# A change to a kernel

A Trainium2 kernel in Tile for eight cores. Each change is traced through the code before it is run; then its result is given, and at the end why.

## The inputs

From the reference program:

~~~python
D_MODEL = 1024
BATCH = 1
SEQ = 2048
DEPTH = 2
HEAD_DIM = 64
ATTN_WIDTH = D_MODEL
N_Q_HEADS = ATTN_WIDTH // HEAD_DIM
N_KV_HEADS = N_Q_HEADS // 4
Q_PER_KV = N_Q_HEADS // N_KV_HEADS
KV_WIDTH = N_KV_HEADS * HEAD_DIM
WINDOW = 128
ATTN_BLOCK = 128
D_INNER = D_MODEL
SSM_HEAD_DIM = 64
N_SSM_HEADS = D_INNER // SSM_HEAD_DIM
N_SSM_GROUPS = 2
SSM_HEADS_PER_GROUP = N_SSM_HEADS // N_SSM_GROUPS
D_STATE = 128
CONV_WIDTH = 4
CHUNK = 128
CONV_CH = D_INNER + 2 * N_SSM_GROUPS * D_STATE
MIX_WIDTH = ATTN_WIDTH + D_INNER
IN_SPLITS = tuple(int(s) for s in np.cumsum([ATTN_WIDTH, KV_WIDTH, KV_WIDTH, ATTN_WIDTH, D_INNER, CONV_CH]))
IN_WIDTH = IN_SPLITS[-1] + N_SSM_HEADS
DEEPNORM_ALPHA = (2.0 * DEPTH) ** 0.25
DEEPNORM_BETA = (8.0 * DEPTH) ** -0.25
LN_EPS = 1e-5
RMS_EPS = 1e-5
kernel_name = "hybrid_swa_sink_ssd_deepnorm"
_drawn_inputs = setup_float32
def setup_float32(seed: int = 0) -> dict:
    key = jax.random.key(0)
    ks = jax.random.split(key, 12)
    f32 = jnp.float32
    x = jax.random.normal(ks[0], (BATCH, SEQ, D_MODEL), f32)
    w_in = jax.random.normal(ks[1], (DEPTH, D_MODEL, IN_WIDTH), f32) * D_MODEL ** -0.5
    conv_w = jax.random.normal(ks[2], (DEPTH, CONV_WIDTH, CONV_CH), f32) * CONV_WIDTH ** -0.5
    conv_b = jax.random.normal(ks[3], (DEPTH, CONV_CH), f32) * 0.02
    dt0 = jnp.exp(jax.random.uniform(ks[4], (DEPTH, N_SSM_HEADS), f32) * (jnp.log(0.1) - jnp.log(0.001)) + jnp.log(0.001))
    dt_bias = dt0 + jnp.log(-jnp.expm1(-dt0))
    a_log = jnp.log(jax.random.uniform(ks[5], (DEPTH, N_SSM_HEADS), f32, 1.0, 16.0))
    d_skip = 1.0 + 0.1 * jax.random.normal(ks[6], (DEPTH, N_SSM_HEADS), f32)
    ssm_norm_w = 1.0 + 0.02 * jax.random.normal(ks[7], (DEPTH, D_INNER), f32)
    sinks = jax.random.normal(ks[8], (DEPTH, N_Q_HEADS), f32)
    w_out = jax.random.normal(ks[9], (DEPTH, MIX_WIDTH, D_MODEL), f32) * (MIX_WIDTH ** -0.5 * DEEPNORM_BETA)
    ln_g = 1.0 + 0.02 * jax.random.normal(ks[10], (DEPTH, D_MODEL), f32)
    ln_b = 0.02 * jax.random.normal(ks[11], (DEPTH, D_MODEL), f32)
    return {"x": x, "w_in": w_in, "conv_w": conv_w, "conv_b": conv_b, "dt_bias": dt_bias,
            "a_log": a_log, "d_skip": d_skip, "ssm_norm_w": ssm_norm_w, "sinks": sinks,
            "w_out": w_out, "ln_g": ln_g, "ln_b": ln_b}
def setup_float32(seed=0):
    import zlib
    import numpy as np
    out = dict(_drawn_inputs(seed))
    spreads = {}
    factors = {'conv_b': 5.864, 'ssm_norm_w': 8.0, 'sinks': 67.087}
    for name, (base, spread) in spreads.items():
        noise = np.random.default_rng([zlib.crc32(name.encode()), seed]).standard_normal(out[name].shape)
        drawn = base * np.exp(spread * noise) if base else spread * noise
        out[name] = __import__('jax').numpy.asarray(drawn.astype(out[name].dtype))
    for name, factor in factors.items():
        out[name] = (out[name] * factor).astype(out[name].dtype)
    return out
def setup_inputs():
    return {k: jnp.asarray(v).astype(jnp.bfloat16) for k, v in setup_float32(0).items()}
~~~

## The kernel

This version passes the check below. Parts that the changes do not touch are left out, as marked.

~~~python
import numpy as np
import ml_dtypes
import concourse.bass as bass
import concourse.tile as tile
from concourse import mybir
from concourse.libnrt import PhysicalAddress, get_dma_mask_from_physical, logical_to_physical_core_id
F32 = mybir.dt.float32
BF16 = mybir.dt.bfloat16
U8 = mybir.dt.uint8
ALU = mybir.AluOpType
ACTF = mybir.ActivationFunctionType
AX = mybir.AxisListType
GROUPS = [list(range(8))]
ALPHA = (2.0 * 2) ** 0.25
NBUF = 8
MANUAL = {mybir.EngineType.PE, mybir.EngineType.DVE}
def input_shard_spec():
    return {}
def _constants():
    p = np.arange(128)
    bf = ml_dtypes.bfloat16
    r, c = p[:, None], p[None, :]
    le = (r <= c).astype(np.float32)
    gt = (r > c).astype(np.float32)
    cbf = np.zeros((128, 512), bf)
    cbf[:, 0:128] = np.eye(128).astype(bf)
    cbf[:, 128:256] = le.astype(bf)
    cbf[:, 256:384] = gt.astype(bf)
    mask = np.broadcast_to((c <= r)[:, None, :], (128, 2, 128)).astype(np.uint8).reshape(128, 256)
    cbf[:, 384:512] = np.ascontiguousarray(mask).view(bf)
    cf = np.concatenate([((r - c) % 128).astype(np.float32), le, gt, np.ones((128, 128), np.float32)], 1)
    core = np.zeros((8, 128, 8), np.float32)
    for k in range(8):
        core[k, :, 0] = 0.0 if k == 0 else 1.0
        core[k, :, 4] = 1.0e30 if k == 0 else 0.0
        for t in range(3):
            if k > 0:
                core[k, 3 * (k - 1) + t, 1 + t] = 1.0
    return {"cbf": cbf, "cf": cf, "core": core}
def kernel(tc, ins, outs):
    nc = tc.nc
    V, S, G, T, SY = nc.vector, nc.scalar, nc.gpsimd, nc.tensor, nc.sync
    cons = {k: nc.inline_tensor(v, name="c_" + k) for k, v in _constants().items()}
    x, w_in, w_out = ins["x"], ins["w_in"], ins["w_out"]
    out = outs[0]
    from contextlib import ExitStack
    with ExitStack() as st:
        cp = st.enter_context(tc.sbuf_pool(name="const", bufs=1))
        wp = st.enter_context(tc.sbuf_pool(name="wts", bufs=NBUF))
        lp = st.enter_context(tc.sbuf_pool(name="layer", bufs=1))
# ... lines 51 to 53 left out
        ptp = st.enter_context(tc.psum_pool(name="ptp", bufs=2))
        pid_s = SY.partition_id()
        pid_g = G.partition_id()
        def mm_tile():
            return pmm.tile([128, 512], F32, name="mm", tag="mm")
        def s_tile(i):
            return psS.tile([128, 512], F32, name=f"S{i % 2}", tag=f"S{i % 2}")
        def tp_tile():
            return ptp.tile([128, 1024], BF16, name="tp", tag="tp")
        xtok = [lp.tile([128, 1024], BF16, name=f"xtok{b}", tag=f"xtok{b}") for b in range(2)]
        cbf = cp.tile([128, 512], BF16, name="cbf")
        S.dma_start(out=cbf[:], in_=cons["cbf"][:, :])
        cf = cp.tile([128, 512], F32, name="cf")
        dist = cf[:, 0:128]
        ident, le_b, gt_b = cbf[:, 0:128], cbf[:, 128:256], cbf[:, 256:384]
        mask_u8 = cbf[:, 384:512].bitcast(U8).rearrange("p (a t) -> p a t", a=2)
        WCH = []
        orders = ((1024, 0, 512, 4608, 3584, 4096, 2560, 3072, 1536, 2048),
                  (1024, 2560, 3072, 0, 512, 4608, 3584, 4096, 1536, 2048))
        for l in range(2):
            WCH += [(l, c) for c in orders[l]] + [(l, -1 - r) for r in range(4)]
        wtile = {}
        wnext = [0]
        def load_next(parts=1, after=None, early=0, between=None, columns=False):
            i = wnext[0]
            if i >= len(WCH):
                return
            wnext[0] += 1
            l, c0 = WCH[i]
            if c0 >= 0:
                t = wp.tile([128, 8, 512], BF16, name="w", tag="w")
                src = w_in[l, :, c0:c0 + 512].rearrange("(k p) c -> p k c", p=128)
                if after is not None:
                    G.tensor_copy(t[0:1, 0, 0:1], after)
                if columns:
                    for q in range(2):
                        cs = slice(q * 256, (q + 1) * 256)
                        SY.dma_start(out=t[:, :, cs], in_=src[:, :, cs])
                    parts = 0
                n = 8 // max(parts, 1)
                for q in range(parts):
                    if between is not None and q == 1:
                        between()
                    (S if q < early else SY).dma_start(out=t[:, q * n:(q + 1) * n, :], in_=src[:, q * n:(q + 1) * n, :])
            else:
                r0 = (-1 - c0) * 512
                t = wp.tile([128, 4, 1024], BF16, name="w", tag="w")
                SY.dma_start(out=t[:], in_=w_out[l, r0:r0 + 512, :].rearrange("(c p) m -> p c m", p=128))
            wtile[(l, c0)] = t
        load_x = lambda: [SY.dma_start(out=xtok[b][:], in_=x[0, bass.ds(pid_s * 256 + 128 * b, 128), :])
                          for b in range(2)]
        load_next(4, early=1, between=load_x)
        halo24 = lp.tile([3, 1024], BF16, name="halo3", tag="halo0")
        SY.dma_start(out=halo24[:], in_=x[0, bass.ds((pid_s * 256 + 2045) % 2048, 3), :])
        core = cp.tile([128, 8], F32, name="core")
        SY.dma_start(out=core[:], in_=cons["core"][bass.ds(pid_s, 1), :, :].rearrange("o p t -> (o p) t"))
        load_next(columns=True)
        SY.dma_start(out=cf[:], in_=cons["cf"][:, :])
        vrA = cp.tile([120, 128], BF16, name="vrA")
        G.dma_start(out=vrA[96:120, :], in_=ins["conv_b"].rearrange("l (c p) -> (l c) p", p=128))
        G.dma_start(out=vrA[0:96, :], in_=ins["conv_w"].rearrange("l k (c p) -> (l k c) p", p=128))
        wdt2 = cp.tile([128, 2, 8, 16], BF16, name="wdt2")
        SY.dma_start(out=wdt2[:, 0], in_=w_in[0, :, 5120:5136].rearrange("(k p) c -> p k c", p=128))
        b4 = cp.tile([128, 4, 32], BF16, name="b4")
        for i, nm in enumerate(("dt_bias", "a_log", "d_skip", "sinks")):
            G.dma_start(out=b4[:, i, :], in_=ins[nm].rearrange("l h -> (l h)").partition_broadcast(128))
        for _ in range(2):
            load_next()
        vrB = cp.tile([16, 128], BF16, name="vrB")
        G.dma_start(out=vrB[0:8, :], in_=ins["ln_g"][0].rearrange("(c p) -> c p", p=128))
        G.dma_start(out=vrB[8:16, :], in_=ins["ln_b"][0].rearrange("(c p) -> c p", p=128))
        def build_diag(l):
            d = lp.tile([128, 48, 128], BF16, name="diag", tag="diag")
            for t0, t1 in ((8, 12), (0, 8)):
                for k in range(4):
                    G.affine_select(out=d[:, k * 12 + t0:k * 12 + t1, :],
                                    in_=cwb[:, l * 48 + k * 12 + t0:l * 48 + k * 12 + t1].unsqueeze(2)
                                    .to_broadcast([128, t1 - t0, 128]),
                                    compare_op=ALU.is_equal, fill=0.0, base=0, pattern=[[0, t1 - t0], [-1, 128]],
                                    channel_multiplier=1)
            return d
        def open_exchange(l):
            kvall = lp.tile([128, 8, 512], BF16, name="kvall", tag="kvall")
            stin = lp.tile([128, 8, 132], BF16, name="stin", tag="stin")
            prev = lp.tile([128, 8, 128], BF16, name="prev", tag="prev")
            outs_ = [kvall, stin, prev]
            if l == 0:
                outs_.append(lp.tile([24, 1024], BF16, name="halo_n", tag="halo1"))
            cm = tc.collective(replica_groups=GROUPS, shared_outs=[t[:] for t in outs_], sems=len(outs_))
            return cm, cm.__enter__(), outs_
        def exchange(cc, i, dst, src, **how):
            inc = cc.remote_dma_broadcast_einops(dst[:], src, remote_sem=cc.sems[i], **how)
            cc.wait_inc(cc.sems[i], inc, acquire=[dst[:]])
# ... lines 147 to 160 left out
        def v_project(l, xT, vsb, hm, b):
            wkv = wtile[(l, 1024)]
            ps = mm_tile()
            for k in range(8):
                T.matmul(ps[:, 0:256], lhsT=xT[:, k, 4 + 128 * b:132 + 128 * b],
                         rhs=wkv[:, k, 256:512], start=k == 0, stop=k == 7)
            S.copy(vsb[:, b, :], ps[:, 0:256])
            if b == 1:
                S.copy(hm[:, 256:512], ps[:, 0:256])
        def k_project(l, xT, kT, kTs, hm, t0=0, t1=256):
# ... lines 171 to 185 left out
            def v_step(b, k):
                T.matmul(pv[b][:, 0:256], lhsT=xT[:, k, 4 + 128 * b:132 + 128 * b],
                         rhs=wkv[:, k, 256:512], start=k == 0, stop=k == 7)
# ... lines 189 to 207 left out
        def zs_project(l, xT, gzs, b, n, k0=0, k1=8):
            wz = wtile[(l, 2560 + 512 * n)]
            if k0 == 0:
                zps[n] = s_tile(n)
            ps = zps[n]
            for k in range(k0, k1):
                T.matmul(ps[:], lhsT=xT[:, k, 4 + 128 * b:132 + 128 * b], rhs=wz[:, k, :],
                         start=k == 0, stop=k == 7)
            if k1 < 8:
                return
            th = sp.tile([128, 512], BF16, name="th5", tag="b1", bufs=4)
            S.activation(th[:], ps[:], ACTF.Tanh, scale=0.5)
            V.scalar_tensor_tensor(gzs[:, b, n * 512:(n + 1) * 512], th[:], 1.0, ps[:], ALU.add, ALU.mult)
        region = st.enter_context(tc.manual_schedule(engines=MANUAL))
        idle = lp.tile([128, 512], BF16, name="idle", tag="qT0")
        V.memset(idle[:], 0.0)
        def warm_up(n):
            ps = mm_tile()
            for _ in range(n):
                T.matmul(ps[:], lhsT=idle[:, 0:128], rhs=idle[:], start=True, stop=True)
        ones = cp.tile([1, 256], BF16, name="ones")
        V.memset(ones[:], 1.0)
        warm = cp.tile([1, 8], F32, name="warm")
        S.activation(warm[:], ones[:, 0:8], ACTF.Exp)
        xT = lp.tile([128, 8, 260], BF16, name="xT", tag="xT")
        warm_up(8)
        for b in range(2):
            for i, copy in enumerate((V.tensor_copy, S.copy)):
                tp = tp_tile() if i == 0 else psS.tile([128, 1024], BF16, name="tpS", tag=f"S{b}")
                for k in range(4):
                    T.transpose(tp[:, k * 128:(k + 1) * 128], xtok[b][:, (4 * i + k) * 128:(4 * i + k + 1) * 128], ident)
                copy(xT[:, 4 * i:4 * i + 4, 4 + 128 * b:132 + 128 * b],
                     tp[:, 0:512].rearrange("p (k t) -> p k t", k=4))
        cm, cc, ex_outs = open_exchange(0)
        for l in range(2):
            last = l == 1
            def bcd(nm, tag):
                t = lp.tile([128, 1024], BF16, name=tag, tag=tag)
                G.dma_start(out=t[:], in_=ins[nm][l].partition_broadcast(128))
                return t
            def bch(ap):
                return ap.unsqueeze(2).to_broadcast([128, 16, 64])
            def bc8(ap):
                return ap.unsqueeze(2).to_broadcast([128, 8, 64])
            def bc2(ap):
                return ap.unsqueeze(1).to_broadcast([128, 2, 16])
            kT = lp.tile([128, 2, 256], BF16, name="kT", tag="kT")
            kTs = lp.tile([128, 2, 256], BF16, name="kTs", tag="kTs")
            vsb = lp.tile([128, 2, 256], BF16, name="vsb", tag="vsb")
            hm = lp.tile([128, 512], BF16, name="hm", tag="hm")
            gzs = lp.tile([128, 2, 1024], BF16, name="gzs", tag="gzs")
            if l == 0:
                kv_project(l, xT, kT, kTs, vsb, hm)
            else:
                v_project(l, xT, vsb, hm, 0)
                zs_project(l, xT, gzs, 0, 0)
                k_project(l, xT, kT, kTs, hm, 0, 128)
                ln_T_prev(1)
                zs_project(l, xT, gzs, 0, 1)
                k_project(l, xT, kT, kTs, hm, 128, 256)
                v_project(l, xT, vsb, hm, 1)
            if l == 1:
                load_next()
            if l == 0:
                tp = tp_tile()
                T.transpose(tp[:, :120], vrA[:], ident[:120, :120])
                cwb = cp.tile([128, 96], BF16, name="cwb")
                V.tensor_scalar(cwb[:], tp[:, :96], 0.5, None, ALU.mult)
                cbb = cp.tile([128, 24], F32, name="cbb")
                V.tensor_scalar(cbb[:], tp[:, 96:120], 0.5, None, ALU.mult)
                distB = cp.tile([128, 128], F32, name="distB")
                V.scalar_tensor_tensor(distB[:], cf[:, 128:256], core[:, 4:5], dist, ALU.mult, ALU.add)
                V.copy_predicated(distB[:], mask_u8[:, 0, :], dist)
                sel = cp.tile([24, 3], BF16, name="sel")
                V.tensor_copy(sel[:], core[0:24, 1:4])
                flag = core[:, 0:1]
                sel3 = cp.tile([3, 3], BF16, name="sel3")
                V.tensor_scalar(sel3[:], ident[0:3, 0:3], core[0:3, 0:1], None, ALU.mult)
                bf = cp.tile([128, 4, 2, 16], F32, name="bf")
                V.tensor_copy(bf[:].rearrange("p a l h -> p (a l h)"), b4[:].rearrange("p a h -> p (a h)"))
                ae = cp.tile([128, 2, 16], F32, name="ae")
                S.activation(ae[:], bf[:, 1], ACTF.Exp)
                V.tensor_scalar(ae[:], ae[:], -1.0, None, ALU.mult)
                nsink = cp.tile([128, 2, 16], F32, name="nsink")
                V.tensor_scalar(nsink[:], bf[:, 3], -1.0, None, ALU.mult)
                dcol = cp.tile([128, 2, 8], F32, name="dcol")
                for a in range(2):
                    V.tensor_copy(dcol[64 * a:64 * a + 64], bf[64 * a:64 * a + 64, 2].rearrange(
                        "p l (k a) -> p l k a", a=2)[:, :, :, a])
                neghalf = cp.tile([128, 2], F32, name="neghalf")
                V.memset(neghalf[:], -0.5)
                eps = cp.tile([128, 1], F32, name="eps")
                V.memset(eps[:], 1.0e-5)
                alibi = [cp.tile([128, 8, 128], F32, name=f"alibi{kp}") for kp in range(2)]
                def set_alibi(eng, kp, d):
                    for h in range(8):
                        eng.tensor_scalar(alibi[kp][:, h, :], d, float(2.0 ** (-8.0 * (8 * kp + h + 1) / 16)), None,
                                          ALU.mult)
                G.dma_start(out=wdt2[:, 1], in_=w_in[1, :, 5120:5136].rearrange("(k p) c -> p k c", p=128))
            if l == 1:
                cm, cc, ex_outs = open_exchange(l)
            kvall, stin, prev = ex_outs[:3]
            exchange(cc, 0, kvall, hm[:], repeat="R p f -> S p R f")
            if l == 0:
                for _ in range(NBUF - 3):
                    load_next(1, hm[0:1, 0:1])
            diag = build_diag(l)
            diagD = lp.tile([128, 8, 128], BF16, name="diagD", tag="diagD")
            G.affine_select(out=diagD[:], in_=dcol[:, l, :].unsqueeze(2).to_broadcast([128, 8, 128]),
                            compare_op=ALU.is_equal, fill=0.0, base=0, pattern=[[0, 8], [-1, 128]],
                            channel_multiplier=1)
            wdt = wdt2[:, l]
            dt = lp.tile([128, 2, 16], F32, name="dt", tag="dt")
            dA = lp.tile([128, 2, 16], F32, name="dA", tag="dA")
            dAb = lp.tile([128, 2, 16], BF16, name="dAb", tag="dAb")
            def softplus():
                pd = mm_tile()
                for b in range(2):
                    for k in range(8):
                        T.matmul(pd[:, b * 16:b * 16 + 16], lhsT=xT[:, k, 4 + 128 * b:132 + 128 * b], rhs=wdt[:, k, :],
                                 start=k == 0, stop=k == 7)
                u = sp.tile([128, 2, 16], F32, name="u", bufs=1)
                V.tensor_tensor(u[:], pd[:, 0:32].rearrange("p (b h) -> p b h", b=2), bc2(bf[:, 0, l, :]), ALU.add)
                e1 = sp.tile([128, 2, 16], F32, name="e1", bufs=1)
                V.scalar_tensor_tensor(e1[:], u[:], -1.0, u[:], ALU.mult, ALU.min)
                S.activation(e1[:], e1[:], ACTF.Exp)
                S.activation(e1[:], e1[:], ACTF.Ln, bias=1.0)
                S.activation(warm[:], e1[0:1, 0, 0:8], ACTF.Exp)
                return u, e1
            def softplus_end(u, e1):
                V.scalar_tensor_tensor(dt[:], u[:], 0.0, e1[:], ALU.max, ALU.add)
                V.tensor_tensor(dA[:], dt[:], bc2(ae[:, l, :]), ALU.mult)
                V.tensor_copy(dAb[:], dA[:])
            ex = lp.tile([128, 3, 2, 16], F32, name="ex", tag="ex")
            ecs, dte, cdec = ex[:, 0], ex[:, 1], ex[:, 2]
            dd0 = lp.tile([128, 16], F32, name="dd0", tag="dd0")
            def cumsums():
                pc = mm_tile()
                for i in range(3):
                    T.matmul(pc[:, i * 32:(i + 1) * 32], lhsT=cf[:, 128 + i * 128:256 + i * 128],
                             rhs=dA[:].rearrange("p b h -> p (b h)"), start=True, stop=True)
                S.activation(ex[:].rearrange("p a b h -> p (a b h)"), pc[:, 0:96], ACTF.Exp)
                V.tensor_tensor(dd0[:], dte[:, 0, :], cdec[:, 1, :], ALU.mult)
            def halo_cols():
                ph = mm_tile()
                for k in range(8):
                    T.matmul(ph[:, k * 3:(k + 1) * 3], lhsT=halo24[:, k * 128:(k + 1) * 128], rhs=sel[:] if l > 0 else sel3[:],
                             start=True, stop=True)
                if l == 0:
                    V.tensor_copy(xT[:, :, 1:4], ph[:, 0:24].rearrange("p (k t) -> p k t", k=8))
                else:
                    fb = sp.tile([128, 8], F32, name="fb", bufs=1)
                    V.tensor_scalar(fb[:], lnc[:, 8:16], flag, None, ALU.mult)
                    for k in range(8):
                        V.tensor_scalar(xT[:, k, 1:4], ph[:, k * 3:(k + 1) * 3], lnc[:, k:k + 1],
                                        fb[:, k:k + 1], ALU.mult, ALU.add)
            xsT = lp.tile([128, 8, 256], BF16, name="xsT", tag="xsT")
            bcT = lp.tile([128, 4, 256], BF16, name="bcT", tag="bcT")
            xrs = {}
            def xproj(c):
                wx = wtile[(l, 3584 + 512 * (c // 4))]
                ps = s_tile(0) if c == 7 else mm_tile()
                o = (c % 4) * 128
                for k in range(8):
                    T.matmul(ps[:, :259], lhsT=wx[:, k, o:o + 128], rhs=xT[:, k, 1:260],
                             start=k == 0, stop=k == 7)
                xr = sp.tile([128, 260], BF16, name="xr", bufs=3)
                S.copy(xr[:, 0:259], ps[:, :259])
                xrs[c] = xr
                if c % 4 == 3:
                    load_next()
            def xconv(c):
                xr = xrs.pop(c)
# ... lines 381 to 385 left out
                th = sp.tile([128, 256], BF16, name="th", bufs=3)
                S.activation(th[:], pcv[:, :256], ACTF.Tanh, bias=bias)
                hb = sp.tile([128, 256], BF16, name="hb", bufs=2)
                S.activation(hb[:], pcv[:, :256], ACTF.Identity, bias=bias)
                dst = xsT[:, c, :] if c < 8 else bcT[:, c - 8, :]
                if c in (8, 9, 10, 11, 0, 1, 2, 3, 4, 5):
                    hu = sp.tile([128, 256], F32, name="hu", bufs=2)
                    G.tensor_tensor(hu[:], th[:], hb[:], ALU.mult)
                    G.tensor_tensor(dst, hu[:], hb[:], ALU.add)
                else:
                    V.scalar_tensor_tensor(dst, th[:], 1.0, hb[:], ALU.add, ALU.mult)
            qTs = [lp.tile([128, 4, 256], BF16, name=f"qT{kp}", tag=f"qT{kp}") for kp in range(2)]
            def q_tile(kp, g):
                wq = wtile[(l, 512 * kp)]
                ps = mm_tile()
                for k in range(8):
                    T.matmul(ps[:, :256], lhsT=wq[:, k, g * 128:(g + 1) * 128],
                             rhs=xT[:, k, 4:260], start=k == 0, stop=k == 7)
                S.activation(qTs[kp][:, g, :], ps[:, :256], ACTF.Copy, scale=-0.125)
                if g == 3 and (l == 1 or kp == 1):
                    if l == 0:
                        load_next(1, qTs[1][0:1, 3, 0:1])
                    load_next()
            kvh = lp.tile([128, 768], BF16, name="kvh", tag="kvh")
            def halo_kv():
                G.tensor_copy(kvh[:, 256:768],
                              kvall[:].rearrange("p r f -> p (r f)")[:, bass.ds(((pid_g + 7) % 8) * 512, 512)])
                G.tensor_copy(kvh[64:128, 0:256], kvh[0:64, 256:512])
                G.tensor_copy(kvh[0:64, 0:256], kvh[64:128, 256:512])
            acc = {}
            def att_a(kp, b, gp):
                kv = 2 * kp + gp
                qT = qTs[kp]
                if gp == 0:
                    acc[kp, b] = (sp.tile([128, 8], F32, name="mx"), sp.tile([128, 8], F32, name="sm"))
                mx, sm = acc[kp, b]
                pe = sp.tile([128, 4, 128], F32, name="pe", tag="f2", bufs=2)
                P = sp.tile([128, 4, 128], BF16, name="P")
                Ss = [psS.tile([128, 2, 256], F32, name=f"S{s}", tag=f"S{s}") for s in range(2)]
                for gi in range(2):
                    for s in range(2):
                        pr = slice(64 * s, 64 * s + 64)
                        ks = kT if s == gp else kTs
                        lq = qT[pr, 2 * gp + gi, b * 128:(b + 1) * 128]
                        if b == 1:
                            T.matmul(Ss[s][:, gi, :], lhsT=lq, rhs=ks[pr, kp, 0:256], start=True, stop=True)
                        else:
                            kh = 256 if s == gp else 0
                            T.matmul(Ss[s][:, gi, 0:128], lhsT=lq, rhs=kvh[pr, kh + kp * 128:kh + (kp + 1) * 128],
                                     start=True, stop=True)
                    if b == 0:
                        for s in range(2):
                            pr = slice(64 * s, 64 * s + 64)
                            ks = kT if s == gp else kTs
                            lq = qT[pr, 2 * gp + gi, b * 128:(b + 1) * 128]
                            T.matmul(Ss[s][:, gi, 128:256], lhsT=lq, rhs=ks[pr, kp, 0:128],
                                     start=True, stop=True)
                for s in range(2):
                    V.copy_predicated(Ss[s][:, :, 0:128], mask_u8, Ss[s][:, :, 128:256])
                    for gi in range(2):
                        h = 4 * kv + 2 * gi + s
                        i, j = 2 * s + gi, 4 * gp + 2 * gi + s
                        V.tensor_tensor_reduce(pe[:, i, :], Ss[s][:, gi, 0:128], alibi[kp][:, h - 8 * kp, :],
                                               op0=ALU.add, op1=ALU.min, scale=1.0,
                                               scalar=nsink[:, l, h:h + 1], accum_out=mx[:, j:j + 1])
                        S.activation(P[:, i, :], pe[:, i, :], ACTF.Exp, bias=mx[:, j:j + 1], scale=-1.0,
                                     accum_out=sm[:, j:j + 1])
                acc[kp, b, gp] = P
                if gp == 1:
                    es = sp.tile([128, 8], F32, name="es")
                    V.tensor_tensor(es[:], bf[:, 3, l, 8 * kp:8 * kp + 8], mx[:], ALU.add)
                    S.activation(es[:], es[:], ACTF.Exp)
                    acc[kp, b, "es"] = es
            def att_b(kp, b, gp):
                P = acc.pop((kp, b, gp))
                tp = tp_tile()
                for i in range(4):
                    T.transpose(tp[:, i * 128:(i + 1) * 128], P[:, i, :], ident)
                tv = tp[:, 0:512].rearrange("p (i t) -> p i t", i=4)
                po = sp.tile([128, 4, 128], BF16, name="po")
                pp = sp.tile([128, 4, 128], BF16, name="pp")
                V.tensor_tensor(po[:], tv, le_b.unsqueeze(1).to_broadcast([128, 4, 128]), ALU.mult)
                V.tensor_tensor(pp[:], tv, gt_b.unsqueeze(1).to_broadcast([128, 4, 128]), ALU.mult)
                acc[kp, b, gp, 1] = (po, pp)
            an = {}
            def att_c(kp, b, gp):
# ... lines 472 to 478 left out
                for s in range(2):
                    for gi in range(2):
                        i, j = 2 * s + gi, 4 * gp + 2 * gi + s
                        o = av[:, j * 64:(j + 1) * 64]
                        T.matmul(o, lhsT=po[:, i, :], rhs=vsb[:, b, kv * 64:(kv + 1) * 64],
                                 start=True, stop=False)
                        T.matmul(o, lhsT=pp[:, i, :], rhs=vprev, start=False, stop=True)
            def att_d(kp, b):
                av = acc[kp, b, "av"]
                mx, sm = acc[kp, b]
                es = acc.pop((kp, b, "es"))
                den = sp.tile([128, 8], F32, name="den")
                V.tensor_tensor(den[:], sm[:], es[:], ALU.add)
                V.reciprocal(den[:], den[:])
                a_ = sp.tile([128, 8, 64], BF16, name="an", bufs=4)
                V.scalar_tensor_tensor(a_[:], av[:].rearrange("p (h d) -> p h d", h=8), 0.5,
                                       den[:].unsqueeze(2).to_broadcast([128, 8, 64]), ALU.mult, ALU.mult)
                an[kp, b] = a_
            gzt = {}
            def za_tile(kp, g):
                wz = wtile[(l, 1536 + 512 * kp)]
                if g == 0:
                    gzt[kp] = lp.tile([128, 4, 256], BF16, name=f"gz{kp}", tag=f"gz{kp}")
# ... lines 502 to 505 left out
                th = sp.tile([128, 256], BF16, name="th", bufs=3)
                S.activation(th[:], ps[:, :256], ACTF.Tanh, scale=0.5)
                V.scalar_tensor_tensor(gzt[kp][:, g, :], th[:], 1.0, ps[:, :256], ALU.add, ALU.mult)
                if g == 3:
                    load_next()
            def gate(kp, b):
                tp = tp_tile()
                for g in range(4):
                    T.transpose(tp[:, g * 128:(g + 1) * 128],
                                an[kp, b][:, 2 * g:2 * g + 2, :].rearrange("p h d -> p (h d)"), ident)
                V.tensor_tensor(attT[kp][:, :, b * 128:(b + 1) * 128], tp[:, 0:512].rearrange("p (g t) -> p g t", g=4),
                                gzt[kp][:, :, b * 128:(b + 1) * 128], ALU.mult)
            xdt, btok = {}, {}
            def b_tok(c):
                tb = tp_tile()
                for g in range(2):
                    T.transpose(tb[:, g * 128:(g + 1) * 128], bcT[:, g, c * 128:(c + 1) * 128], ident)
                bt = sp.tile([128, 256], BF16, name="btok")
                S.copy(bt[:], tb[:, 0:256])
                btok[c] = bt
            def x_tok(c, g):
                tp = tp_tile()
                for k in range(4):
                    T.transpose(tp[:, k * 128:(k + 1) * 128], xsT[:, 4 * g + k, c * 128:(c + 1) * 128], ident)
                if g == 0:
                    xdt[c] = lp.tile([128, 16, 64], BF16, name=f"xdt{c}", tag=f"xdt{c}")
                hs = slice(8 * g, 8 * g + 8)
                V.tensor_tensor(xdt[c][:, hs, :], tp[:, 0:512].rearrange("p (h d) -> p h d", h=8),
                                bc8(dt[:, c, hs]), ALU.mult)
            xds = {}
            def x_decay(eng, c, g, f):
                e = sp.tile([128, 8, 64], BF16, name="xdd", tag="xdd", bufs=4)
                hs = slice(8 * g, 8 * g + 8)
                eng.tensor_tensor(e[:], xdt[c][:, hs, :], bc8(f[:, hs]), ALU.mult)
                xds[c, g] = e
            msg = lp.tile([128, 8, 132], BF16, name="msg", tag="msg")
            def states(g):
                ps = mm_tile()
                for c in (0, 1):
                    T.matmul(ps[:], lhsT=btok[c][:, g * 128:(g + 1) * 128],
                             rhs=xds[c, g][:].rearrange("p h d -> p (h d)"), start=c == 0, stop=c == 1)
                S.copy(msg[:, g * 4:(g + 1) * 4, 0:128], ps[:].rearrange("p (o f) -> p o f", o=4))
            def send_states():
                dec = sp.tile([128, 8, 2], F32, name="dec", bufs=1)
                V.tensor_tensor(dec[:], cdec[:, 0, :].rearrange("p (o h) -> p o h", o=8),
                                cdec[:, 1, :].rearrange("p (o h) -> p o h", o=8), ALU.mult)
                V.tensor_copy(msg[:, :, 128:130], dec[:])
                V.tensor_tensor(msg[:, :, 130:132], dec[:], msg[:, :, 128:130], ALU.subtract)
                exchange(cc, 1, stin, msg[:], rearrange="R p S f -> S p R f")
            scans = {}
            def scan(r0, r1):
                if r0 == 0:
                    carry = sp.tile([128, 8, 2, 64], F32, name="carry", tag="f4")
                    V.memset(carry[:, 0, :, :], 0.0)
                    rdec = sp.tile([128, 8, 2], F32, name="rdec", bufs=1)
                    V.tensor_tensor(rdec[:], stin[:, :, 128:130], stin[:, :, 130:132], ALU.add)
                    scans[0] = carry, rdec, lp.tile([128, 8, 128], BF16, name="pmsg", tag="pmsg")
                carry, rdec, pmsg = scans[0]
                for r in range(r0, r1):
                    for h in range(2):
                        V.scalar_tensor_tensor(carry[:, r + 1, h, :], carry[:, r, h, :], rdec[:, r, h:h + 1],
                                               stin[:, r, h * 64:(h + 1) * 64], ALU.mult, ALU.add)
                lo = r0 + 1 if r0 else 0
                (V if r1 == 7 else G).tensor_copy(pmsg[:, lo:r1 + 1, :], carry[:, lo:r1 + 1].rearrange("p r h d -> p r (h d)"))
# ... lines 570 to 572 left out
            def decay_cb(c):
                pcb = mm_tile()
                for g in range(2):
                    T.matmul(pcb[:, g * 128:(g + 1) * 128], lhsT=bcT[:, g, c * 128:(c + 1) * 128],
                             rhs=bcT[:, 2 + g, c * 128:(c + 1) * 128], start=True, stop=True)
                cbms[c] = pcb
            def decay_cbm(c):
                pcb = cbms[c]
                cbms[c] = sp.tile([128, 2, 128], BF16, name="cbm")
                V.tensor_tensor(cbms[c][:], pcb[:, 0:256].rearrange("p (g t) -> p g t", g=2),
                                le_b.unsqueeze(1).to_broadcast([128, 2, 128]), ALU.mult)
            def decay_q(c, q4):
                hs = slice(q4 * 4, q4 * 4 + 4)
                R = sp.tile([128, 4, 128], BF16, name="R", tag="R", bufs=4)
# ... lines 587 to 589 left out
                ps = mm_tile()
                T.matmul(ps[:], lhsT=gt_b, rhs=R[:].rearrange("p h t -> p (h t)"), start=True, stop=True)
                lx = sp.tile([128, 4, 128], BF16, name="lx", tag="b1", bufs=4)
                S.activation(lx[:].rearrange("p h t -> p (h t)"), ps[:], ACTF.Exp)
# ... lines 594 to 596 left out
            def own_state():
                for g in range(2):
                    x_decay(G, 0, g, dte[:, 0, :])
                for g in range(2):
                    hs = slice(g * 8, g * 8 + 8)
                    ps = mm_tile()
                    T.matmul(ps[:], lhsT=btok[0][:, g * 128:(g + 1) * 128],
                             rhs=xds[0, g][:].rearrange("p h d -> p (h d)"), start=True, stop=True)
                    S.copy(s0[:, hs, :].rearrange("p h d -> p (h d)"), ps[:])
            pv0 = prev[:].rearrange("p o (h d) -> p (o h) d", h=2)
            def prev_state():
                tmp1 = sp.tile([128, 16, 64], F32, name="tmp1", tag="f4")
                G.tensor_tensor(tmp1[:], pv0, bch(cdec[:, 0, :]), ALU.mult)
                G.tensor_tensor(prev1, tmp1[:], s0, ALU.add)
            t1s, gts, sss = {}, {}, {}
            def y_off(c, g):
                hs = slice(g * 8, g * 8 + 8)
                pvc = pv0 if c == 0 else prev1
                po_ = s_tile(0) if c == 0 and g == 0 else mm_tile()
                T.matmul(po_[:], lhsT=bcT[:, 2 + g, c * 128:(c + 1) * 128],
                         rhs=pvc[:, hs, :].rearrange("p h d -> p (h d)"), start=True, stop=True)
                t1 = sp.tile([128, 8, 64], BF16, name="t1", tag="b1", bufs=4)
                V.tensor_tensor(t1[:], po_[:].rearrange("p (h d) -> p h d", h=8), bc8(ecs[:, c, hs]), ALU.mult)
                t1s[c, g] = t1
            def y_all(c, g):
                if g == 0:
                    gts[c] = sp.tile([128, 2, 512], BF16, name="gt", tag="b2", bufs=2)
                    sss[c] = sp.tile([128, 2], F32, name="ss")
# ... lines 625 to 629 left out
                for h in range(8):
                    T.matmul(py[:, h * 64:(h + 1) * 64], lhsT=mid[:, 16 * c + g * 8 + h, :],
                             rhs=xdt[c][:, g * 8 + h, :], start=False, stop=False)
                T.matmul(py[:], lhsT=ident, rhs=t1s[c, g][:].rearrange("p h d -> p (h d)"), start=False, stop=True)
                V.tensor_tensor(gt[:, g, :], py[:], gzs[:, c, g * 512:(g + 1) * 512], ALU.mult)
                sq = sp.tile([128, 512], BF16, name="sq", tag="P")
                S.activation(sq[:], gt[:, g, :], ACTF.Square, scale=512.0 ** -0.5, accum_out=ss[:, g:g + 1])
            gns, ssmT = {}, {}
            def y_rs(c):
                gt, ss = gts[c], sss[c]
                rs = sp.tile([128, 2], F32, name="rs")
                G.tensor_scalar(rs[:], ss[:], 4.0e-5, None, ALU.add)
                G.tensor_tensor(rs[:], rs[:], neghalf[:], ALU.pow)
                gns[c] = rs
            def y_norm(c):
                gt, rs = gts[c], gns[c]
                gn = sp.tile([128, 1024], BF16, name="gn", tag="b2", bufs=2)
                for g in range(2):
                    V.scalar_tensor_tensor(gn[:, g * 512:(g + 1) * 512], gt[:, g, :], rs[:, g:g + 1],
                                           wnb[:, g * 512:(g + 1) * 512], ALU.mult, ALU.mult)
                gns[c] = gn
            def y_T(c, halves=(0, 1)):
                for i in halves:
                    tag = (("vsb", "kT"), ("hm", "kTs"))[c][i]
                    tp = tp_tile()
                    for k in range(4):
                        T.transpose(tp[:, k * 128:(k + 1) * 128], gns[c][:, (4 * i + k) * 128:(4 * i + k + 1) * 128], ident)
                    ssmT[c, i] = lp.tile([128, 4, 128], BF16, name=f"ssmT{c}{i}", tag=tag)
                    S.copy(ssmT[c, i][:].rearrange("p k t -> p (k t)"), tp[:, 0:512])
            ops, rr = {}, {}
            def out_part(b, n, i0, i1):
                if i0 == 0:
                    ops[b, n] = (psS.tile([128, 512], F32, name=f"S{n}", tag=f"S{n}") if b == 0 else mm_tile())
# ... lines 663 to 670 left out
                if i1 == 16:
                    if n == 0:
                        rr[b] = (sp.tile([128, 1024], F32, name="r", tag="f4"),
                                 sp.tile([128, 4 if last and b == 1 else 2, 6], F32, name=f"bst{b}", bufs=1))
                    r, bst = rr[b]
                    V.scalar_tensor_tensor(r[:, n * 512:(n + 1) * 512], xtok[b][:, n * 512:(n + 1) * 512],
                                           float(ALPHA), ps[:], ALU.mult, ALU.add)
                    if last and b == 1:
                        for q in range(2 * n, 2 * n + 2):
# ... lines 680 to 682 left out
            def out_quarter(q, i0, i1):
# ... lines 684 to 690 left out
                if i1 == 16:
                    r, bst = rr[1]
                    V.scalar_tensor_tensor(r[:, cs], xtok[1][:, cs], float(ALPHA), ops[q][:, 0:256],
                                           ALU.mult, ALU.add)
                    V.bn_stats(bst[:, q, :], r[:, cs])
            def ln_stats(b):
                r, bst = rr[b]
                mv = sp.tile([128, 2], F32, name="mv")
                V.bn_aggr(mv[:], bst[:].rearrange("p a b -> p (a b)"))
                rstd = sp.tile([128, 1], F32, name="rstd")
                if last and b == 1:
                    S.activation(rstd[:], mv[:, 1:2], ACTF.Sqrt, bias=eps[:])
                else:
                    G.tensor_scalar(rstd[:], mv[:, 1:2], 1.0e-5, None, ALU.add)
                    G.tensor_tensor(rstd[:], rstd[:], neghalf[:, 0:1], ALU.pow)
                return r, mv, rstd
            nrms = {}
            def ln_mid(b):
                r, mv, rstd = ln_stats(b)
                nrm = sp.tile([128, 1024], BF16, name="nrm", tag="nrm")
                V.tensor_scalar(nrm[:], r[:], mv[:, 0:1], rstd[:], ALU.subtract, ALU.mult)
                nrms[b] = nrm
                if b == 1:
                    exchange(cc, 3, ex_outs[3], nrm[125:128, :], repeat="R p f -> S (R p) f")
            def ln_T(b):
                nrm = nrms[b]
                tps = [tp_tile() for _ in range(2)]
                for k in range(8):
                    T.transpose(tps[k // 4][:, k % 4 * 128:(k % 4 + 1) * 128], nrm[:, k * 128:(k + 1) * 128], ident)
                for k in (0, 4, 1, 5, 2, 6, 3, 7):
                    dst = xT_n[:, k, 4 + 128 * b:132 + 128 * b]
                    src = tps[k // 4][:, k % 4 * 128:(k % 4 + 1) * 128]
                    if k >= 4:
                        S.activation(dst, src, ACTF.Identity, bias=lnc[:, 8 + k:9 + k], scale=lnc[:, k:k + 1])
                    else:
                        V.tensor_scalar(dst, src, lnc[:, k:k + 1], lnc[:, 8 + k:9 + k], ALU.mult, ALU.add)
            pieces = {0: [(0, 512), (512, 1024)], 1: [(0, 256), (256, 512), (512, 1024)]}
            def ln_last(b):
                r, mv, rstd = ln_stats(b)
                obf = lp.tile([128, 1024], BF16, name=f"ob{b}", tag=f"xdt{b}")
                rr[b] = (r, rstd, obf, mv)
                ln_center(b, *pieces[b][0])
                if b == 0:
                    ln_center(b, *pieces[b][1])
                else:
                    V.reciprocal(rstd[:], rstd[:])
            def ln_center(b, c0, c1):
                r, rstd, obf, mv = rr[b]
                cs = slice(c0, c1)
                V.scalar_tensor_tensor(r[:, cs], r[:, cs], mv[:, 0:1], lng[:, cs], ALU.subtract, ALU.mult)
            def fin_of(b, c0, c1):
                return fins[2 * b + c0 // 512][:, :, c0 % 512:c0 % 512 + c1 - c0]
            def ln_send(b):
                r, rstd, obf, mv = rr[b]
                sends = []
                for n, (c0, c1) in enumerate(pieces[b]):
                    cs = slice(c0, c1)
                    if b == 1 and n:
                        ln_center(b, c0, c1)
                    V.scalar_tensor_tensor(obf[:, cs], r[:, cs], rstd[:], lnb[:, cs], ALU.mult, ALU.add)
                    sends.append((2 * b + n, fin_of(b, c0, c1), obf[:, cs]))
                send_to_root(fcc, sends)
            def store_all():
                for arm in tc.Switch({mybir.EngineType.SP: pid_s}, 8):
                    if arm == 0:
                        for b in range(2):
                            ov = out[0].rearrange("(r b p) d -> b p r d", r=8, b=2)[b]
                            for c0, c1 in pieces[b]:
                                cs = slice(c0, c1)
                                SY.dma_start(out=ov[:, 0, cs], in_=rr[b][2][:, cs])
                                SY.dma_start(out=ov[:, 1:8, cs], in_=fin_of(b, c0, c1)[:, 1:8, :])
            for g in range(4):
                q_tile(0, g)
                if g == 1:
                    ue = softplus()
                    if l == 0:
                        set_alibi(V, 0, dist)
                        set_alibi(V, 1, dist)
            att_a(0, 1, 0)
            softplus_end(*ue)
            halo_cols()
            q_tile(1, 0)
            q_tile(1, 1)
            q_tile(1, 2)
            att_a(0, 1, 1)
            q_tile(1, 3)
            att_b(0, 1, 0)
            cumsums()
            if l == 0:
                tp = tp_tile()
                T.transpose(tp[:, :16], vrB[:], ident[:16, :16])
                lnc = cp.tile([128, 16], F32, name="lnc")
                V.tensor_copy(lnc[:], tp[:, :16])
            halo_kv()
            wnb, lng, lnb = bcd("ssm_norm_w", "wnb"), bcd("ln_g", "lng"), bcd("ln_b", "lnb")
            groups = [(0, 1, 0), (0, 1, 1), (1, 1, 0), (1, 1, 1), (0, 0, 0), (0, 0, 1), (1, 0, 0), (1, 0, 1)]
            tiles = [8, 9, 10, 11, 0, 1, 2, 3, 4, 5, 6, 7]
# ... lines 788 to 795 left out
            for i in range(2, 9):
                if i < 8:
                    att_a(*groups[i])
                if i in (2, 4):
                    set_alibi(V, i // 2 - 1, distB[:])
                if i == 8:
                    x_tok(1, 0)
# ... lines 803 to 813 left out
                if i % 2:
                    att_d(*groups[i - 2][:2])
                att_b(*groups[i - 1])
                for f, c in part[2 if i < 8 else 1:]:
                    f(c)
                if i == 4:
                    b_tok(0)
                if i == 5:
                    b_tok(1)
            for f, c in seq[pos:]:
                f(c)
            att_c(*groups[7])
            decay_cb(0)
            decay_cb(1)
            states(0)
            zs_project(l, xT, gzs, 1, 1, 0, 4)
            x_tok(0, 1)
            x_decay(G, 0, 1, dd0[:])
            x_tok(1, 1)
            x_decay(V, 1, 1, dte[:, 1, :])
            att_d(*groups[7][:2])
            decay_cbm(0)
            decay_cbm(1)
            zs_project(l, xT, gzs, 1, 1, 4, 8)
            zs_project(l, xT, gzs, 1, 0, 0, 4)
            states(1)
            send_states()
            if l == 0:
                set_alibi(V, 0, dist)
            zs_project(l, xT, gzs, 1, 0, 4, 8)
            if l == 0:
                zs_project(l, xT, gzs, 0, 1)
            load_next()
            mid = lp.tile([128, 48, 128], BF16, name="mid", tag="diag")
            s0 = mid[:, 32:40, :].rearrange("p a t -> p (a t)").rearrange("p (h d) -> p h d", h=16)
            prev1 = mid[:, 40:48, :].rearrange("p a t -> p (a t)").rearrange("p (h d) -> p h d", h=16)
            if l == 0:
                zs_project(l, xT, gzs, 0, 0)
            load_next()
            za_tile(0, 0)
            decay_q(0, 0)
            za_tile(0, 1)
            decay_q(0, 1)
            za_tile(0, 2)
# ... lines 858 to 863 left out
            late = lp.tile([128, 8, 256], BF16, name="late", tag="kvall")
# ... lines 865 to 874 left out
            if last:
                cm.__exit__(None, None, None)
                fins = [wp.tile([128, 8, 512], BF16, name="fin", tag="w") for _ in range(4)]
            gate(1, 0)
# ... lines 879 to 916 left out
            else:
                y_all(1, 1)
                y_rs(1)
                y_norm(1)
                set_alibi(V, 1, dist)
                out_part(0, 0, 8, 16)
                out_part(0, 1, 8, 16)
                xT_n = lp.tile([128, 8, 260], BF16, name="xT_n", tag="xT")
# ... lines 925 to 931 left out
                ln_mid(1)
            cm.__exit__(None, None, None)
            if last:
                store_all()
            for _ in range(4):
                load_next()
            if not last:
                xtok_n = [None, None]
                for b in range(2):
                    xtok_n[b] = lp.tile([128, 1024], BF16, name=f"xtok{b}", tag=f"xtok{b}")
                    G.tensor_tensor(xtok_n[b][:], nrms[b][:], lng[:], ALU.mult)
                    G.tensor_tensor(xtok_n[b][:], xtok_n[b][:], lnb[:], ALU.add)
                ln_T_prev = ln_T
                xT, xtok, halo24 = xT_n, xtok_n, ex_outs[3]
~~~

## The check

Each version is built for the chip and then run in the instruction-level simulator with its race detector on. The run must end, and the outputs must be finite and agree with the reference within bounds. A version can fail by a data race, a semaphore race, a deadlock, NaN or inf, wrong values, a read of memory that it has not written, or a refusal by the build. The simulator fills memory that was never written with NaN and refuses most reads of bytes that still belong to an earlier tile. Tile gives a tile its slot at its first write; tiles of one tag take their slots in the order in which the code first writes them, while other ready work may be reordered; a deadlock over slots is found when the kernel is built.

## Change 1, to the kernel above

~~~diff
--- before.py
+++ after.py
@@ -88,6 +88,8 @@
                 if columns:
                     for q in range(2):
                         cs = slice(q * 256, (q + 1) * 256)
+                        if q == 1:
+                            between()
                         SY.dma_start(out=t[:, :, cs], in_=src[:, :, cs])
                     parts = 0
                 n = 8 // max(parts, 1)
@@ -107,13 +109,13 @@
         SY.dma_start(out=halo24[:], in_=x[0, bass.ds((pid_s * 256 + 2045) % 2048, 3), :])
         core = cp.tile([128, 8], F32, name="core")
         SY.dma_start(out=core[:], in_=cons["core"][bass.ds(pid_s, 1), :, :].rearrange("o p t -> (o p) t"))
-        load_next(columns=True)
+        wdt2 = cp.tile([128, 2, 8, 16], BF16, name="wdt2")
+        load_next(columns=True, between=lambda: SY.dma_start(
+            out=wdt2[:, 0], in_=w_in[0, :, 5120:5136].rearrange("(k p) c -> p k c", p=128)))
         SY.dma_start(out=cf[:], in_=cons["cf"][:, :])
         vrA = cp.tile([120, 128], BF16, name="vrA")
         G.dma_start(out=vrA[96:120, :], in_=ins["conv_b"].rearrange("l (c p) -> (l c) p", p=128))
         G.dma_start(out=vrA[0:96, :], in_=ins["conv_w"].rearrange("l k (c p) -> (l k c) p", p=128))
-        wdt2 = cp.tile([128, 2, 8, 16], BF16, name="wdt2")
-        SY.dma_start(out=wdt2[:, 0], in_=w_in[0, :, 5120:5136].rearrange("(k p) c -> p k c", p=128))
         b4 = cp.tile([128, 4, 32], BF16, name="b4")
         for i, nm in enumerate(("dt_bias", "a_log", "d_skip", "sinks")):
             G.dma_start(out=b4[:, i, :], in_=ins[nm].rearrange("l h -> (l h)").partition_broadcast(128))
@@ -275,30 +277,31 @@
                 V.tensor_scalar(cwb[:], tp[:, :96], 0.5, None, ALU.mult)
                 cbb = cp.tile([128, 24], F32, name="cbb")
                 V.tensor_scalar(cbb[:], tp[:, 96:120], 0.5, None, ALU.mult)
-                distB = cp.tile([128, 128], F32, name="distB")
-                V.scalar_tensor_tensor(distB[:], cf[:, 128:256], core[:, 4:5], dist, ALU.mult, ALU.add)
-                V.copy_predicated(distB[:], mask_u8[:, 0, :], dist)
-                sel = cp.tile([24, 3], BF16, name="sel")
-                V.tensor_copy(sel[:], core[0:24, 1:4])
-                flag = core[:, 0:1]
-                sel3 = cp.tile([3, 3], BF16, name="sel3")
-                V.tensor_scalar(sel3[:], ident[0:3, 0:3], core[0:3, 0:1], None, ALU.mult)
                 bf = cp.tile([128, 4, 2, 16], F32, name="bf")
                 V.tensor_copy(bf[:].rearrange("p a l h -> p (a l h)"), b4[:].rearrange("p a h -> p (a h)"))
                 ae = cp.tile([128, 2, 16], F32, name="ae")
                 S.activation(ae[:], bf[:, 1], ACTF.Exp)
-                V.tensor_scalar(ae[:], ae[:], -1.0, None, ALU.mult)
+                alibi = [cp.tile([128, 8, 128], F32, name=f"alibi{kp}") for kp in range(2)]
                 nsink = cp.tile([128, 2, 16], F32, name="nsink")
-                V.tensor_scalar(nsink[:], bf[:, 3], -1.0, None, ALU.mult)
                 dcol = cp.tile([128, 2, 8], F32, name="dcol")
+                neghalf = cp.tile([128, 2], F32, name="neghalf")
+                eps = cp.tile([128, 1], F32, name="eps")
+                distB = cp.tile([128, 128], F32, name="distB")
+                sel = cp.tile([24, 3], BF16, name="sel")
+                flag = core[:, 0:1]
+                sel3 = cp.tile([3, 3], BF16, name="sel3")
                 for a in range(2):
                     V.tensor_copy(dcol[64 * a:64 * a + 64], bf[64 * a:64 * a + 64, 2].rearrange(
                         "p l (k a) -> p l k a", a=2)[:, :, :, a])
-                neghalf = cp.tile([128, 2], F32, name="neghalf")
-                V.memset(neghalf[:], -0.5)
-                eps = cp.tile([128, 1], F32, name="eps")
-                V.memset(eps[:], 1.0e-5)
-                alibi = [cp.tile([128, 8, 128], F32, name=f"alibi{kp}") for kp in range(2)]
+                def late_constants():
+                    V.tensor_scalar(ae[:], ae[:], -1.0, None, ALU.mult)
+                    V.tensor_scalar(nsink[:], bf[:, 3], -1.0, None, ALU.mult)
+                    V.memset(neghalf[:], -0.5)
+                    V.memset(eps[:], 1.0e-5)
+                    V.scalar_tensor_tensor(distB[:], cf[:, 128:256], core[:, 4:5], dist, ALU.mult, ALU.add)
+                    V.copy_predicated(distB[:], mask_u8[:, 0, :], dist)
+                    V.tensor_copy(sel[:], core[0:24, 1:4])
+                    V.tensor_scalar(sel3[:], ident[0:3, 0:3], core[0:3, 0:1], None, ALU.mult)
                 def set_alibi(eng, kp, d):
                     for h in range(8):
                         eng.tensor_scalar(alibi[kp][:, h, :], d, float(2.0 ** (-8.0 * (8 * kp + h + 1) / 16)), None,
@@ -761,9 +764,10 @@
                                 SY.dma_start(out=ov[:, 1:8, cs], in_=fin_of(b, c0, c1)[:, 1:8, :])
             for g in range(4):
                 q_tile(0, g)
-                if g == 1:
+                if g == 0:
                     ue = softplus()
                     if l == 0:
+                        late_constants()
                         set_alibi(V, 0, dist)
                         set_alibi(V, 1, dist)
             att_a(0, 1, 0)
@@ -831,10 +835,10 @@
             x_decay(G, 0, 1, dd0[:])
             x_tok(1, 1)
             x_decay(V, 1, 1, dte[:, 1, :])
+            zs_project(l, xT, gzs, 1, 1, 4, 8)
             att_d(*groups[7][:2])
             decay_cbm(0)
             decay_cbm(1)
-            zs_project(l, xT, gzs, 1, 1, 4, 8)
             zs_project(l, xT, gzs, 1, 0, 0, 4)
             states(1)
             send_states()
~~~

### Trace

**Step 1. The hunks.**
- a) `load_next`: the `columns` branch calls `between()` at `q == 1`, between the two SP DMAs into the same `w` tile.
- b) `wdt2` is created earlier. The SP DMA of `wdt2[:, 0]` becomes that `between`, and so precedes the `cf` load.
- c) The layer-0 constants: tile creations are reordered. Writes of `nsink`, `neghalf`, `eps`, `distB`, `sel`, `sel3` and the negation of `ae` move into `late_constants()`. All are tiles of `cp` with names of their own.
- d) `softplus()` moves from `g == 1` to `g == 0`, so its `mm` bank comes one tile earlier. `late_constants()` is called after it when `l == 0`.
- e) `zs_project(l, xT, gzs, 1, 1, 4, 8)` moves ahead of `att_d` and both `decay_cbm`. It touches the S1 bank, a `b1` slot and `gzs`.

**Step 2. Hunk a: can `between` be None when called?** The new call has no guard, unlike `if between is not None and q == 1`. The printed call with `columns=True` passes a lambda. For that call, trip q=0 writes `t[:, :, 0:256]`, trip q=1 runs the lambda and then writes `t[:, :, 256:512]`, and `parts = 0` makes the later loop empty, so `between` runs once. The other printed caller, `load_next(4, early=1, between=load_x)`, has `columns=False`; its loop calls `load_x` at q=1 as before. The tile `w` gets its slot at the q=0 write. The inserted DMA goes to a `const` tile, so it changes no order within tag `w`.

**Step 3. Hunk b: who writes `wdt2[:, 0]` before its first read?** `wdt2 = cp.tile(...)` stands before the call whose lambda names it, and the lambda runs inside that call. Source `w_in[0, :, 5120:5136]` rearranged is [128, 8, 16], the shape of `wdt2[:, 0]`. The first reader is `softplus`, through `wdt[:, k, :]`, traced afterwards. The second half comes from `G.dma_start(out=wdt2[:, 1], ...)`, in layer 0, on disjoint bytes. The Trainium skill's "DMA: Bandwidth & Descriptors" says that one queue does not order the completion of its DMAs. Here no transfer reads what another writes, and each consumer gets a wait on its own producer from the tracked access.

**Step 4. Hunk c: does anything read a late constant before `late_constants()`?** The readers in code order:
- `dcol` feeds `diagD` before the q loop. Its copies stayed in place, with `bf` written just above; both trips a=0 and a=1 are there, covering partitions 0–63 and 64–127.
- `bf[:, 0, l, :]` feeds `softplus`, and that write also stayed.
- `ae` is read as the decay rate by `V.tensor_tensor(dA[:], dt[:], bc2(ae[:, l, :]), ALU.mult)` in `softplus_end`, called after the q loop and hence after the negation. The sign is right.
- `nsink` is read in `att_a(0, 1, 0)`, right after the q loop.
- `sel3` is read in `halo_cols` for l=0, after `softplus_end`; `sel` is read there for l=1.
- `distB` is read by `set_alibi(V, i // 2 - 1, distB[:])` at i=2 and 4.
- `neghalf` is read in `y_rs` and `ln_stats`, and `eps` in the last layer's `ln_stats`.

`flag` is only a view of `core`, whose DMA is unchanged. Each printed first read follows its write.

**Step 5. Names and operands.** `late_constants` is defined under `if l == 0` and called under `if l == 0`. Its free names (among them `ae`, `nsink`, `distB`, `sel`, `sel3`, `dist`, `core`) are bound before the call and not rebound in layer 1. The instructions are the same ones on the same engine, with the same shapes. `ae` is written by ScalarE `Exp` and then negated in place on VectorE; that pair is still traced in this order, so the dependency stands. The const pool has the same tiles as before, so no space grows.

**Step 6. Hunk d: can the earlier softplus block the manual engines?** PE order becomes `q_tile(0,0)` (8 matmuls), 16 matmuls into `pd`, then `q_tile(0,1)`, (0,2), (0,3). `pd` needs a `mm` slot; earlier holders are released by ScalarE or VectorE evacuations traced before. `pd` is released by the `u` addition, the first VectorE instruction of `softplus`. VectorE then runs `e1`, the constants and 16 alibi products. Of these, `distB` and the alibis wait on `cf`; the negation waits on ScalarE's `Exp` of `bf[:, 1]`, which needs only `bf`. None waits on a later matmul. In layer 1, `u` and `e1` (bufs=1) were last read by layer 0's `softplus_end`, long before. `pd` uses columns 0:32 with one group per 16 columns, finished one after another, unchanged. `xT[:, k, 4 + 128 * b:132 + 128 * b]` excludes halo columns 1:4, so running ahead of `halo_cols` is harmless.

**Step 7. Hunk e: does VectorE now wait on PE work that waits on `att_d`?** `att_d` and `decay_cbm` contain no PE instruction, so PE order is unchanged: `x_tok(1, 1)` transposes, S1 matmuls k=4..7, S0 matmuls k=0..3, `states(1)`. VectorE's order becomes `x_decay`, gating of S1, `att_d`, `decay_cbm` twice. The gating needs `Tanh`, which needs matmul k=7 into S1. The `k0 == 0` half already opened S1 earlier. What could block it? Only a holder of S1 released by `att_d`, namely `av`.

**Step 8. Is `av` in S1?** The line that creates it is left out in `att_c`. Visible evidence: `att_a` first-writes both S tags on every trip while an `av` stays open from the gp=0 `att_c` to its `att_d`, which the odd trips place after a further `att_a`. With one buffer per S tag, an `av` there would already block that order, so it would lie elsewhere; the pool line giving the count is left out too. No printed line puts `av` in S1.

**Step 9. Other resources of the moved call.** The four held `mm` candidates (`av`, two `pcb`, `states(0)`) stay held a little longer on VectorE. PE's next `mm` request is `states(1)`; by then VectorE needs only S1's matmuls, which precede it on PE. `th5` takes a `b1` slot, and neither `att_d` nor `decay_cbm` uses that tag, so its first-write order is the same. `zps[1]` is not overwritten in between: the call for n=0 sets `zps[0]`. `gzs[:, 1, 512:1024]` is disjoint from every operand of `att_d` and `decay_cbm`. The "PSUM" collision rule concerns same bank and quadrant: ScalarE and VectorE both read S1, but VectorE needs `th`, so it follows `Tanh`.

**Step 10. Weighing.** No printed line yields a fault. The riskiest new ordering is VectorE's gating ahead of `att_d`; it is closed by `zps[n] = s_tile(n)` having been opened in the earlier half and by the absence of PE work in the skipped calls, with `av`'s placement as the unseen remainder. The riskiest moved write is the `ae` negation, closed by `softplus_end(*ue)` coming after the loop. The forecast is a pass with unchanged values.

Verdict before the run: it passes the check (chance of passing: 88 in 100).

### Result

The version passed the check.

## Why change 1 passed

A near version read memory that it had not written, or went out of bounds:

~~~text
concourse.bass_interp.WorkerFailure: Worker process crashed during simulation: 1 (exit code 1), 2 (exit code 1), 3 (exit code 1), 4 (exit code 1), 5 (exit code 1), 6 (exit code 1), 7 (exit code 1), 8 (exit code 1)
Worker 1 raised RuntimeError: Attempt to read data for sbuf tensor dcol_270 (id: 40) accessed memory that's uninitialized
(The other workers' errors are in this exception's `raised`, and on stderr.)
~~~

From that version to this one:

~~~diff
--- before.py
+++ after.py
@@ -291,10 +291,10 @@
                 flag = core[:, 0:1]
                 sel3 = cp.tile([3, 3], BF16, name="sel3")
+                for a in range(2):
+                    V.tensor_copy(dcol[64 * a:64 * a + 64], bf[64 * a:64 * a + 64, 2].rearrange(
+                        "p l (k a) -> p l k a", a=2)[:, :, :, a])
                 def late_constants():
                     V.tensor_scalar(ae[:], ae[:], -1.0, None, ALU.mult)
                     V.tensor_scalar(nsink[:], bf[:, 3], -1.0, None, ALU.mult)
-                    for a in range(2):
-                        V.tensor_copy(dcol[64 * a:64 * a + 64], bf[64 * a:64 * a + 64, 2].rearrange(
-                            "p l (k a) -> p l k a", a=2)[:, :, :, a])
                     V.memset(neghalf[:], -0.5)
                     V.memset(eps[:], 1.0e-5)
~~~

The easiest place to break was the block of setup writes deferred into `late_constants()`. That function is called only at `g == 0` of the q loop, while `diagD` is built before that loop by a GpSimd `affine_select` with `in_=dcol[:, l, :]`. The line that keeps this right is the `for a in range(2): V.tensor_copy(dcol[64 * a:64 * a + 64], ...)` loop, left in place just after `bf` is filled. Its two trips cover partitions 0–63 and 64–127.

The near version had that loop inside `late_constants()`. The read of `dcol` was then traced ahead of its only writes, so no dependency could hold the read back, and the simulator reported "sbuf tensor dcol_270 ... accessed memory that's uninitialized". The message names only the tensor, but between the creation of `dcol` and the call of `late_constants()` the printed code has one read of it, the `diagD` select.

The other deferred tiles are first read after the call: `nsink` in `att_a(0, 1, 0)`, negated `ae` in `softplus_end`, `sel3` (layer 0) and `sel` (layer 1) in `halo_cols`, `distB` at `i == 2`, `neghalf` in `ln_stats` or `y_rs`, and `eps` in the last layer. The deciding rule, that a read must be traced after its write, follows from the code and the message.

On a chip. No chip run of this version is shown, and a pass in the simulator leaves that open.

The trace in hindsight. The forecast was right, and step 4 decided it: it put `dcol` first among the readers and noted that its copies stayed in place ahead of the q loop, exactly where the near version broke. Three details are false, though none changes the outcome. Step 4 claims code order but lists `ae` before `nsink`, while `att_a(0, 1, 0)` stands before `softplus_end(*ue)`. Step 8 has `att_a` on every trip, but the trip `i == 8` makes no such call. Step 9 says that `states(0)` stays held longer on VectorE, but its bank is emptied by `S.copy(msg[:, g * 4:(g + 1) * 4, 0:128], ...)` on ScalarE, so only `av` and the two `pcb` could be. Recounted: 8 matmuls for `q_tile(0, 0)`, 16 for `pd`, 16 alibi products, two `dcol` trips over 128 partitions. Step 8 rested on left-out lines, the placement of `av` in `att_c` and the pool counts, and said so; in step 9 `av` as a holder of `mm` was a candidate on the same footing, while `pcb` and `states(0)` are printed as `mm_tile()`. The pass settles, for the build and simulator, that moving `zs_project(l, xT, gzs, 1, 1, 4, 8)` ahead of `att_d` closes no slot cycle.

To carry over. When setup writes are deferred into a function called later, list each tile written there and find its first read in code order, including reads by other engines such as a GpSimd select between the old place and the call.
